# A change to a kernel

A Trainium2 kernel in raw Bass. Each change is traced through the code before it is run; then its result is given, and at the end why.

## The inputs

From the reference program:

~~~python
D_MODEL = 1024
BATCH = 1
SEQ = 256
DEPTH = 1
MIX_WIDTH = D_MODEL
MLA_WIDTH = MIX_WIDTH // 2
RET_WIDTH = MIX_WIDTH - MLA_WIDTH
MLA_HEADS = 4
MLA_NOPE_DIM = 128
MLA_ROPE_DIM = 64
MLA_QK_DIM = MLA_NOPE_DIM + MLA_ROPE_DIM
MLA_V_DIM = MLA_WIDTH // MLA_HEADS
MLA_Q_RANK = 256
MLA_KV_RANK = 128
Q_BLOCK = 128
RET_HEADS = 4
RET_HEAD_DIM = RET_WIDTH // RET_HEADS
RET_CHUNK = 128
MEM_TOKENS = 256
CROSS_HEADS = 4
CROSS_HEAD_DIM = D_MODEL // CROSS_HEADS
N_GROUPS = 4
EXPERTS_PER_GROUP = 8
N_EXPERTS = N_GROUPS * EXPERTS_PER_GROUP
TOP_K = 2
EXPERT_FF = 256
ROPE_BASE = 10000.0
EPS = 1e-6
NEG_INF = -1e30
IN_SPLITS = (MLA_Q_RANK, MLA_KV_RANK, MLA_ROPE_DIM, RET_WIDTH, RET_WIDTH, RET_WIDTH, RET_WIDTH)
IN_COLS = sum(IN_SPLITS)
D_RNN = D_MODEL
RG_HEADS = 4
RG_BLOCK = D_RNN // RG_HEADS
RG_C = 8.0
CONV4_WIDTH = 4
D_CONV = D_MODEL
CONV3_WIDTH = 3
D_FF = ((8 * D_MODEL + 3 * 256 - 1) // (3 * 256)) * 256
PLE_DIM = 256
W_IN = sum(IN_SPLITS_2)
def setup_inputs(seed=0):
    out = dict(first_inputs(seed))
    for name, value in second_inputs(seed + 1).items():
        if name != "x":
            out[name + "_2"] = value
    return out
def setup_inputs(seed=0):
    import zlib
    import numpy as np
    out = dict(_drawn_inputs(seed))
    spreads = {}
    factors = {'mla_q_norm_g': 7.698,
     'mla_kv_norm_g': 8.0,
     'mla_q_qk_g': 8.0,
     'mla_k_qk_g': 8.0,
     'ret_gn_g': 12.741,
     'cross_norm_g': 8.0,
     'mem_norm_g': 4.609,
     'cross_q_qk_g': 4.7,
     'cross_k_qk_g': 5.085,
     'b_rg_r_2': 200.0,
     'b_rg_i_2': 200.0,
     'g_ple_2': 200.0,
     'moe_norm_g': 8.0,
     'router_b_group': 8.0,
     'router_b_expert': 8.0,
     'g_mix_2': 8.0,
     'conv4_b_2': 64.0,
     'w_rg_r_2': 64.0,
     'w_rg_i_2': 38.0,
     'lru_lambda_2': 50.064,
     'g_ffn_2': 47.667,
     'p_2': 8.0,
     'conv4_w_2': 8.0,
     'w_ple_gate_2': 8.0,
     'w_ple_2': 8.0}
    for name, (base, spread) in spreads.items():
        noise = np.random.default_rng([zlib.crc32(name.encode()), seed]).standard_normal(out[name].shape)
        drawn = base * np.exp(spread * noise) if base else spread * noise
        out[name] = __import__('jax').numpy.asarray(drawn.astype(out[name].dtype))
    for name, factor in factors.items():
        out[name] = (out[name] * factor).astype(out[name].dtype)
    return out
~~~

## The kernel

This version passes the check below. Parts that the changes do not touch are left out, as marked.

~~~python
from contextlib import ExitStack
import numpy as np
import concourse.bass as bass
from concourse import mybir
F32 = mybir.dt.float32
F32R = mybir.dt.float32r
I32 = mybir.dt.int32
ALU = mybir.AluOpType
ACT = mybir.ActivationFunctionType
AX = mybir.AxisListType.X
P = 128
D = 1024
T = 2
KD = D // P
EPS = 1e-6
SLOT = 2048
RING = 3
HEADS = 4
NOPE, ROPE, QK = 128, 64, 192
CROSS = 256
GROUPS, PER_GROUP = 4, 8
# ... lines 22 to 24 left out
STEPS_FFN = D_FF // FF
# ... lines 26 to 41 left out
    first = np.broadcast_to(np.arange(PER_GROUP, 0, -1), (P, PER_GROUP))
# ... lines 43 to 59 left out
def program(nc, a, out, ctx):
# ... lines 61 to 63 left out
    def sem(name):
        if name not in sems:
            sems[name] = ctx.enter_context(nc.semaphore(name))
        return sems[name]
    bank = [ctx.enter_context(nc.psum_tensor(f"bank{b}", [P, 512], F32)) for b in range(8)]
    stage = sb("stage", [P, RING, SLOT])
    w_hi = sb("w_hi", [P, RING, SLOT], F32R)
    w_lo = sb("w_lo", [P, RING, SLOT], F32R)
    x = sb("x", [P, T, D])
    xs = sb("xs", [P, T, D])
    xT_hi = sb("xT_hi", [P, KD, 2 * P], F32R)
    xT_lo = sb("xT_lo", [P, KD, 2 * P], F32R)
    aT_hi = sb("aT_hi", [P, 2, 2 * P], F32R)
    aT_lo = sb("aT_lo", [P, 2, 2 * P], F32R)
    cT_hi = sb("cT_hi", [P, 3, 2 * P], F32R)
    cT_lo = sb("cT_lo", [P, 3, 2 * P], F32R)
# ... lines 80 to 88 left out
    MEM_G, ATTN_G, CROSS_G, MOE_G, MIX_G, FFN_G, PLE_G = range(7)
# ... lines 90 to 110 left out
    sums, inverse, rstd, half_rstd = (sb(n, [P, T]) for n in ("sums", "inverse", "rstd", "half_rstd"))
# ... lines 112 to 114 left out
    head_sums, head_inv, head_rstd = (sb(n, [P, 16]) for n in ("head_sums", "head_inv", "head_rstd"))
# ... lines 116 to 136 left out
        at = taken[0]
# ... lines 138 to 146 left out
    q_cross = share1.rearrange("p (t n) -> p t n", t=T)
# ... lines 148 to 150 left out
    v_mla = part(T * 512).rearrange("p (t h d) -> p t h d", t=T, h=HEADS)
# ... lines 152 to 162 left out
    qT_n, qT_r, kT_n, kT_r = (turned[:, n * 1024:(n + 1) * 1024].rearrange("p (h t) -> p h t", h=HEADS) for n in range(4))
# ... lines 164 to 198 left out
    embed, ple_gate = sb("embed", [P, T, D]), sb("ple_gate", [P, T, D])
# ... lines 200 to 203 left out
    before = []
    for c in range(4):
        before += [columns(w_kv, 512 * c, 512, h) for h in range(2)]
    U_LAT = len(before)
# ... lines 208 to 216 left out
    U_OUT = len(before)
    U_CQ, U_CO = U_OUT + 4, U_OUT + 8
# ... lines 219 to 229 left out
    FFN_BASE = U_FFN + 1
    U_GATE = FFN_BASE + 3 * STEPS_FFN
# ... lines 232 to 237 left out
    last = []
# ... lines 239 to 244 left out
    def count(u0, per=0, i=0):
        return i * per + u0 if per else u0
    def slot_uses(u0, per=0, i=0):
# ... lines 248 to 261 left out
    hi_ready, lo_ready, unit_done = main.hi_ready, main.lo_ready, main.unit_done
    def load_unit(sp, src, cols, u0, per=0, i=0, st=main):
# ... lines 264 to 267 left out
        dst = stage[:, s, 0:cols]
# ... lines 269 to 271 left out
    def load_both(sp, gate, up, u0, per=0, i=0, st=main):
# ... lines 273 to 277 left out
        for dst, src, landed in ((stage[:, s, 0:half], gate, st.landed), (stage[:, s, half:SLOT], up, st.up_landed)):
# ... lines 279 to 285 left out
    def split_hi(act, cols, u0, per=0, i=0, st=main, ups=None):
# ... lines 287 to 298 left out
    def split_lo(dve, cols, u0, per=0, i=0, st=main, both=False):
        s = u0 % RING
        half = cols // 2
        if both:
            dve.wait_ge(st.half_ready, count(u0 + 1, per, i))
            nc.vector.tensor_tensor(beside(w_lo, s, 0), of_both(s, 0), beside(w_hi, s, 0).bitcast(F32), ALU.subtract)
            dve.wait_ge(st.hi_ready, count(u0 + 1, per, i))
            nc.vector.tensor_tensor(beside(w_lo, s, 1), of_both(s, 1), beside(w_hi, s, 1).bitcast(F32),
                                    ALU.subtract).then_inc(st.lo_ready, 1)
            return
        dve.wait_ge(st.half_ready, count(u0 + 1, per, i))
        nc.vector.tensor_tensor(w_lo[:, s, 0:half], stage[:, s, 0:half], w_hi[:, s, 0:half].bitcast(F32), ALU.subtract)
        dve.wait_ge(st.hi_ready, count(u0 + 1, per, i))
        nc.vector.tensor_tensor(w_lo[:, s, half:cols], stage[:, s, half:cols], w_hi[:, s, half:cols].bitcast(F32),
                                ALU.subtract).then_inc(st.lo_ready, 1)
    products = (["mem_gain"] + [f"mem{n}" for n in range(4)] + ["vec", "gains"] + [f"kc{n}" for n in range(4)]
# ... lines 315 to 321 stand in the diff
                + [f"mix{n}" for n in range(4)]
# ... lines 323 to 336 left out
    def product(eng, name):
        b, g = where[name]
        eng.wait_ge(filled[b - 4], g + 1)
        return bank[b]
    def frees(ins, name):
        ins.then_inc(freed[where[name][0] - 4], 1)
    def been_read(eng, name):
        b, g = where[name]
        eng.wait_ge(freed[b - 4], g + 1)
# ... lines 346 to 377 left out
    (C_K, C_V, C_LAT, C_RQ, C_RK, C_RV, C_UQ, C_UKV, C_RG, C_OUT, C_CQ, C_CO, C_OUT2, C_GATE) = (
        0, 2, 4, 5, 6, 7, 8, 10, 12, 13, 15, 17, 19, 20)
    def pair(c):
        return bank[2 * (c % 2):2 * (c % 2) + 2]
    signalled = [c for c in range(C_CO) if not C_OUT <= c < C_CQ]
    def chunk_read(eng, c):
        eng.wait_ge(chunk_freed[c % 2], sum(d % 2 == c % 2 for d in signalled if d <= c))
    def flat3(v):
        return v.rearrange("p k t -> p (k t)")
    NORMS = ("mem", "attn", "crossq", "moe", "mix", "ffn", "ple", "final")
    ROW_SUMS = ("kc", "lat", "k", "q", "qc")
    ROW_ROOTS = ("kc", "lat", "k", "gn", "q", "qc")
    def nth(names, name):
        return names.index(name) + 1
# ... lines 392 to 394 left out
    def high_ready(eng, name, n):
        eng.wait_ge(sem("xT_hi"), 4 * TURNED.index(name) + nth(TURN_ORDER.get(name, range(4)), n))
    def at_k(name, k):
        return (k + 4) % KD if name in SHIFTED else k
    def copy_half(eng, name, j, dst, scale):
# ... lines 400 to 406 stand in the diff
        if groups > 1:
            with eng.Fori(0, groups - 1) as g:
# ... lines 409 to 429 left out
        tt, ts, stt = nc.vector.tensor_tensor, nc.vector.tensor_scalar, nc.vector.scalar_tensor_tensor
# ... lines 431 to 438 left out
        def first_of_largest(dst, src, best, n, signal=None):
# ... lines 440 to 506 left out
    def _(sp):
        for t in range(T):
            sp.dma_start(xs[:, t], a["mem"][0, P * t:P * t + P]).then_inc(sem(f"mem_loaded{t}"), 16)
# ... lines 510 to 514 left out
        def swiglu_loads(both_of, down_of, base, steps, st=main, before_steps=None):
# ... lines 516 to 521 left out
            def step(i, per=3):
                n = 0 if per else 3 * i
                both(i + 1, 0, base + n + 2, per, i)
                both(i + 1, 1, base + n + 3, per, i)
                load_unit(sp, down_of(i), 2048, base + n + 4, per, i, st)
# ... lines 527 to 569 left out
        for n, unit in enumerate(last):
            load_unit(sp, *unit, U_GATE + n)
# ... lines 572 to 585 stand in the diff
        nc.gpsimd.memset(one_col[:], 1.0).then_inc(sem("ones_set"), 1)
# ... lines 587 to 592 stand in the diff
        pool.dma_start(p_in[:], a["p_2"][0, 0].rearrange("(t p) n -> p t n", p=P)).then_inc(sem("last_loaded"), 16)
# ... lines 594 to 596 left out
    def _(act):
        for dst, src in first_loads:
            act.dma_start(dst, src).then_inc(sem("first_loaded"), 16)
        chain = [0]
        def then(ins):
            chain[0] += 1
            ins.then_inc(sem("act_chain"), 1)
            act.wait_ge(sem("act_chain"), chain[0])
# ... lines 605 to 607 left out
        def splits_to(u):
            while split[0] < u:
                split_hi(act, cols_of(split[0]), split[0], ups=first_ups.get(split[0]))
                split[0] += 1
        def root(dst, src, inverse_ready, n=1):
            act.wait_ge(sem(inverse_ready), n)
            return nc.scalar.activation(dst, src, ACT.Sqrt)
        def warm_up(func):
            then(nc.scalar.activation(warm[:], one_col[:], func))
# ... lines 617 to 619 left out
            nc.scalar.activation(junk[:, 0], src[:, 0], ACT.Square, accum_out=sums[:, 0:1]).then_inc(sem("norm_sums"), 1)
# ... lines 621 to 623 left out
            act.wait_ge(sem("norm_rstd"), n)
# ... lines 625 to 628 left out
        def high_parts(name, gain, pairs=range(4)):
            for n in pairs:
                b = product(act, f"{name}{n}")
                to = at_k(name, 2 * n)
                if gain is None:
                    ins = nc.scalar.activation(flat3(xT_hi[:, to:to + 2]), b[:, :], ACT.Copy)
                else:
                    for j in range(2):
                        k = 2 * n + j
                        ins = nc.scalar.activation(xT_hi[:, to + j], b[:, 256 * j:256 * j + 256], ACT.Copy, scale=norm_g[:, gain, k:k + 1])
                ins.then_inc(sem("xT_hi"), 1)
# ... lines 640 to 647 left out
            ins.then_inc(sem("row_sums"), 1)
        def copy_to(dst, name, rows=P, **kw):
# ... lines 650 to 655 left out
        act.wait_ge(sem("ones_set"), 1)
# ... lines 657 to 665 left out
        def tables():
# ... lines 667 to 678 left out
            nc.scalar.activation(r_hi[:], r_w[:], ACT.Copy).then_inc(sem("router_hi"), 1)
        for c in range(2):
            splits_to(2 * c + 4)
            act.wait_ge(unit_done, 2 * c + 2)
            for t in range(T):
                ins = nc.scalar.activation(k_cross[:, t, 512 * c:512 * c + 512], pair(C_K + c)[t][:, :], ACT.Copy,
                                           scale=rstd[:, t:t + 1])
            ins.then_inc(chunk_freed[(C_K + c) % 2], 1)
        chunk_read(act, C_K)
        chunk_read(act, C_K + 1)
        head_squares(lambda m: k_cross[:, m // 4, 256 * (m % 4):256 * (m % 4) + 256], 8, 256, 0, flat3(xs[:]))
# ... lines 690 to 695 stand in the diff
                                           scale=rstd[:, t:t + 1])
            ins.then_inc(chunk_freed[(C_V + c) % 2], 1)
            if c == 0:
                tables()
                for n in range(4):
                    for j in range(2):
# ... lines 702 to 709 stand in the diff
        act.wait_ge(unit_done, U_LAT + 2)
        for t in range(T):
            ins = nc.scalar.activation(latent[:, t], pair(C_LAT)[t][:, 0:448], ACT.Copy, scale=rstd[:, t:t + 1])
        ins.then_inc(chunk_freed[C_LAT % 2], 1)
# ... lines 714 to 719 left out
        ins.then_inc(sem("row_sums"), 1)
        root(lat_rstd[:], lat_inv[:], "row_inverse", nth(ROW_ROOTS, "lat")).then_inc(sem("row_rstd"), 1)
        def wide_copy(c, u, dst, name=None):
# ... lines 723 to 730 left out
        ins.then_inc(sem("cT_hi"), 1)
# ... lines 732 to 737 left out
        act.wait_ge(unit_done, U_UQ + 1)
# ... lines 739 to 744 left out
            frees(copy_to(r_qT[:, 2 * n:2 * n + 2], f"rq{n}"), f"rq{n}")
# ... lines 746 to 763 stand in the diff
                name = "qk"[w] + "nr"[positions] + str(n)
# ... lines 765 to 773 left out
        turned_copies(0, qT_r, positions=True)
# ... lines 775 to 777 left out
        turned_copies(1, kT_r, positions=True)
# ... lines 779 to 799 left out
        squares(x, xs, [("x_attn", 2)])
        splits_to(U_CQ + 3)
# ... lines 802 to 810 stand in the diff
            return ins
        def turned_queries(n):
            for j in range(2):
                ins = copy_half(act, f"qc{n}", j, q_crossT[:, 2 * n + j], cqk_g[:, 0, j:j + 1])
            frees(ins, f"qc{n}")
# ... lines 816 to 825 left out
# ... lines 826 to 839 stand in the diff
# ... lines 840 to 853 left out
        for t in range(T):
            nc.scalar.activation(xs_hi[:, t], x[:, t], ACT.Copy, scale=rstd[:, t:t + 1]).then_inc(sem("xs_hi"), 1)
# ... lines 856 to 862 left out
        def swiglu(name, base, steps, scale_of):
            def tanhs(e):
# ... lines 865 to 873 stand in the diff
                split_hi(act, SLOT, base + 2, 3, i, ups=ffn_ups(base + 2, i + 1))
                tanhs(i)
                split_hi(act, SLOT, base + 3, 3, i, ups=ffn_ups(base + 3, i + 1))
                high(i)
                if first:
                    for c in range(2):
                        for t in range(T):
                            nc.scalar.activation(embed[:, t, 512 * c:512 * c + 512], bank[2 * c + t][:, :],
                                                 ACT.Copy).then_inc(sem("embed_copied"), 1)
            step(0, first=True)
            with act.Fori(1, steps - 1) as i:
                step(i)
# ... lines 886 to 893 stand in the diff
                gain = gather_g[:, k:k + 1]
                ins = nc.scalar.activation(xg_hi[:, k], part_bank(k)[:, 0:P], ACT.Copy, scale=gain)
# ... lines 896 to 899 left out
            nc.scalar.activation(slot_gates[:, 0:PER_GROUP * groups], bank[7][:, 0:PER_GROUP * groups],
                                 ACT.Copy).then_inc(sem(name + "_slot_gates"), 1)
            def tanh_high(g, j, next_up):
                act.wait_ge(st.unit_done, g * PER_TURN + (up_unit(base, j) + 1))
# ... lines 904 to 910 left out
                nc.scalar.activation(flat3(aT_hi[:])[:, 0:FF], bank[7][:, 0:FF], ACT.Copy).then_inc(sem(name + "_aT_hi"), 1)
# ... lines 912 to 1013 left out
        copy_to(aT_hi[:], "pT").then_inc(sem("pT_hi"), 1)
        act.wait_ge(sem("norm_half"), NORMS.index("ffn") + 1)
# ... lines 1016 to 1020 left out
        splits_to(U_GATE + 3)
        high_parts("ple", PLE_G, (2, 3))
# ... lines 1023 to 1053 stand in the diff
        def then(ins):
            chain[0] += 1
            ins.then_inc(sem("dve_chain"), 1)
            dve.wait_ge(sem("dve_chain"), chain[0])
        split = [0]
        def splits_to(u):
            while split[0] < u:
                split_lo(dve, cols_of(split[0]), split[0], both=split[0] in (U_MOE, U_MOE + 1, U_FFN, U_FFN + 1))
                split[0] += 1
        tt, ts, stt = nc.vector.tensor_tensor, nc.vector.tensor_scalar, nc.vector.scalar_tensor_tensor
# ... lines 1064 to 1070 left out
        def low_parts(name, gain, pairs=range(4)):
            for n in pairs:
                high_ready(dve, name, n)
                b = bank[where[f"{name}{n}"][0]]
                to = at_k(name, 2 * n)
                if gain is None:
                    ins = tt(flat3(xT_lo[:, to:to + 2]), b[:, :], flat3(xT_hi[:, to:to + 2]).bitcast(F32), ALU.subtract)
                else:
                    for j in range(2):
                        k = 2 * n + j
                        ins = low_half(f"{name}{n}", j, xT_lo[:, to + j], xT_hi[:, to + j], norm_g[:, gain, k:k + 1])
                frees(ins, f"{name}{n}")
# ... lines 1083 to 1088 left out
            dve.wait_ge(sem("norm_rstd"), NORMS.index(name) + 1)
# ... lines 1090 to 1094 left out
        def rope(src, dst, lo, hi, ta, tb, heads=HEADS):
# ... lines 1096 to 1131 left out
        splits_to(U_LAT)
# ... lines 1133 to 1141 stand in the diff
        ts(lat_inv[:, 0:2], lat_sums[:, 0:2], 1.0 / 256, EPS, ALU.mult, ALU.add)
        then(ts(lat_inv[:, 2:4], lat_sums[:, 2:4], 1.0 / 128, EPS, ALU.mult, ALU.add))
        nc.vector.reciprocal(lat_inv[:], lat_inv[:]).then_inc(sem("row_inverse"), 1)
        dve.wait_ge(sem("row_rstd"), nth(ROW_ROOTS, "lat"))
# ... lines 1146 to 1150 left out
        dve.wait_ge(sem("cT_hi"), 1)
# ... lines 1152 to 1154 left out
        dve.wait_ge(sem("cT_hi"), 2)
# ... lines 1156 to 1170 left out
        then(rope(k_gained, k_turned, 0, 32, shared(4), shared(5), heads=1))
# ... lines 1172 to 1222 left out
            tt(xs[:, t, 512:1024], xs[:, t, 512:1024], r_gate[:, t], ALU.mult).then_inc(sem("cat_scaled"), 1)
# ... lines 1224 to 1265 left out
        def turned_queries(n):
            b = product(dve, f"qc{n}")
            for j in range(2):
                ins = ts(q_crossT[:, 2 * n + j], b[:, 256 * j:256 * j + 256], cqk_g[:, 0, j:j + 1], None, ALU.mult)
            frees(ins, f"qc{n}")
# ... lines 1271 to 1280 left out
        def cross_inverse(p):
            for t in range(T):
                been_read(dve, f"cs{p}{t}")
# ... lines 1284 to 1296 stand in the diff
        cross_out(0, 0)
# ... lines 1298 to 1329 left out
        for t in range(T):
            dve.wait_ge(sem("xs_hi"), t + 1)
            stt(xs_lo[:, t], x[:, t], rstd[:, t:t + 1], xs_hi[:, t].bitcast(F32), ALU.mult, ALU.subtract).then_inc(sem("xs_lo"), 1)
        routing(dve, then)
        def swiglu(name, base, steps, gate_of):
            def hiddens(e):
# ... lines 1336 to 1338 left out
                for t in range(T):
# ... lines 1340 to 1348 stand in the diff
                split_lo(dve, SLOT, base + 2, 3, i, both=True)
                hiddens(i)
                split_lo(dve, SLOT, base + 3, 3, i, both=True)
                low(i)
            step(0, first=True)
            with dve.Fori(1, steps - 1) as i:
                step(i)
# ... lines 1356 to 1363 stand in the diff
                tt(dst, dst, bank[n][:, :], ALU.add).then_inc(sem(signal), 1)
        def experts(name, st, base, groups, signal, before_sums=None):
# ... lines 1366 to 1387 left out
                dve.wait_ge(sem(name + "_aT_hi"), eighths(g, j + 1))
                tt(flat3(aT_lo[:])[:, 0:FF], bank[7][:, 0:FF], flat3(aT_hi[:])[:, 0:FF].bitcast(F32),
                   ALU.subtract).then_inc(sem(name + "_aT_lo"), 1)
# ... lines 1391 to 1400 left out
            def step(g, j):
                if j:
                    split_lo(dve, SLOT, up_unit(base, j) + 1, PER_TURN, g, st)
                split_lo(dve, SLOT, gate_unit(base, j + 1), PER_TURN, g, st, both=True)
                hidden_low(g, j, True)
                if j == PER_GROUP:
                    sums(g)
                if j == PER_GROUP + 1:
                    add(g)
# ... lines 1410 to 1545 left out
        dve.wait_ge(unit_done, U_GATE)
# ... lines 1547 to 1549 left out
        low_parts("ple", PLE_G, (2, 3))
        halves("ple")
# ... lines 1552 to 1567 stand in the diff
        def result(c, t):
# ... lines 1569 to 1589 stand in the diff
        def three(o, k_hi, k_lo, v_hi, v_lo, start, stop):
            mm(o, k_hi, v_hi, start=start, stop=False)
            mm(o, k_hi, v_lo, start=False, stop=False)
            return mm(o, k_lo, v_hi, start=False, stop=stop)
        def transpose(o, src):
            return nc.tensor.transpose(o, src, ident)
        def chunk_free(c):
            if c >= 2:
                chunk_read(pe, c - 2)
        def wide_unit(u, c, h, cols, th, tl, xt=None, last=None, before={}):
# ... lines 1600 to 1616 left out
        def wide(c, u, cols=512, xt=None, th=xT_hi, tl=xT_lo, free=True):
            if free:
                chunk_free(c)
            for h in range(2):
                wide_unit(u + h, c, h, cols, th, tl, xt)
        def turn(name, src, waits, pairs=range(4)):
            for s, n in waits:
                pe.wait_ge(sem(s), n)
            view = src[:].rearrange("p t (k q) -> p t k q", k=KD)
            for n in pairs:
                b = to_fill(pe, f"{name}{n}")
                for j in range(2):
                    for t in range(T):
                        ins = transpose(b[:, 256 * j + P * t:256 * j + P * t + P], view[:, t, 2 * n + j])
                fills(ins, f"{name}{n}")
# ... lines 1632 to 1640 left out
        b = to_fill(pe, "mem_gain")
# ... lines 1642 to 1648 stand in the diff
                fills(nc.tensor.transpose(b[:, 0:VEC_ROWS], vec_in[:], ident[0:VEC_ROWS, 0:VEC_ROWS]), "vec")
                b = to_fill(pe, "gains")
# ... lines 1651 to 1658 stand in the diff
        for k in range(2):
# ... lines 1660 to 1672 left out
        for c in range(2):
            chunk_free(C_UQ + c)
            for k in range(2):
                for t in range(T):
                    at = 768 * k + 384 * c
# ... lines 1678 to 1706 left out
        wide_unit(U_RG, C_RG, 0, 512, xT_hi, xT_lo, last=lambda: turn_tiles("qn", lambda h, t: q_mla[:, t, h, 0:NOPE]))
# ... lines 1708 to 1721 left out
        wide_unit(U_RG + 1, C_RG, 1, 512, xT_hi, xT_lo,
                  before={1: lambda: turn_tiles("kr", lambda h, t: qk_r[1][:, t, h])})
        for name in ("qn", "qr", "kn", "kr"):
            for n in range(2):
# ... lines 1726 to 1732 stand in the diff
        fills(ins, "s0")
        for n in (1, 2):
            b = to_fill(pe, f"s{n}")
# ... lines 1736 to 1742 stand in the diff
            pe.wait_ge(sem("exped"), 4 + 2 * n)
# ... lines 1744 to 1747 left out
        def self_values():
            for n in range(3):
                been_read(pe, f"pT{n}")
            for t in range(T):
                b = to_fill(pe, f"o{t}")
                for h in range(HEADS):
                    for k in range(t + 1):
                        at = P * h if t == 0 else 512 + 256 * h + P * k
# ... lines 1756 to 1831 left out
        wide_unit(U_CO + 3, C_CO + 1, 1, 512, xT_hi, xT_lo, "catc",
                  last=lambda: turn("moe", x, [("x_cross", 1)], (0, 1)))
        pe.wait_ge(sem("router_lo"), 1)
        for half in range(2):
# ... lines 1836 to 1838 left out
            for k in range(4 * half, 4 * half + 4):
                if k % 2 == 0:
                    been_read(pe, f"moe{k // 2}")
                kk = at_k("moe", k)
# ... lines 1843 to 1846 left out
        for t in range(T):
# ... lines 1848 to 1854 stand in the diff
        mm(b[:, GROUPS:2 * GROUPS], earlier, hot[1], start=True, stop=False)
        mm(b[:, GROUPS:2 * GROUPS], ones[:], hot[0], start=False, stop=True)
# ... lines 1857 to 1888 left out
            def down(g, j, u0):
                pe.wait_ge(st.lo_ready, g * PER_TURN + (u0 + 1) if u0 != last_down(base, groups) else u0 + 1)
                pe.wait_ge(sem(name + "_aT_lo"), eighths(g, j + 1))
                s = u0 % RING
                for k in range(2):
                    for c in range(2):
                        at = D * k + 512 * c
                        ins = three(bank[4 + c][:, :], flat3(aT_hi[:])[:, P * k:P * k + P], flat3(aT_lo[:])[:, P * k:P * k + P],
                                    w_hi[:, s, at:at + 512], w_lo[:, s, at:at + 512],
                                    start=j % PER_GROUP == 0 and k == 0, stop=j % PER_GROUP == LAST and k == 1)
                ins.then_inc(st.unit_done, 1)
            def turn_hidden(g, j):
                pe.wait_ge(sem(name + "_hidden"), eighths(g, j + 1))
                view = hidden[:, 0].rearrange("p (q k) -> p k q", k=2)
                for k in range(2):
                    ins = transpose(bank[7][:, P * k:P * k + P], view[:, k])
                ins.then_inc(sem(name + "_turned"), 1)
# ... lines 1906 to 1920 left out
            def step(g, j):
                gate_up(g, j)
                if j == PER_GROUP + 1:
                    bring_back(g)
                if j:
                    down(g, j - 1, up_unit(base, j) + 1)
                turn_hidden(g, j)
                if j == 0:
                    for n in range(groups):
                        for t in range(T):
                            at = 256 * (n % 2) + P * t
                            ins = transpose(bank[2 + n // 2][:, at:at + P], slot_of[:, t, P * n:P * n + P].bitcast(F32))
                        if n % 2 or groups == 1:
                            ins.then_inc(sem(name + "_sel_turned"), 1)
# ... lines 1935 to 1945 left out
        def swiglu(name, base, steps):
            def columns_of(half, u0, per, i, last=None):
                pe.wait_ge(lo_ready, count(u0 + 1, per, i))
                s = u0 % RING
                for k in range(4):
                    kk = 4 * half + k
# ... lines 1952 to 1955 left out
                    for t in range(T):
                        ins = three(bank[4 + t][:, :], xT_hi[:, kk, P * t:P * t + P], xT_lo[:, kk, P * t:P * t + P],
# ... lines 1958 to 1975 stand in the diff
                        ins.then_inc(sem("down_half"), 1)
                ins.then_inc(unit_done, 1)
            def turn_hidden(e):
                pe.wait_ge(sem(name + "_hidden"), e * 2 + 2)
                view = hidden[:].rearrange("p t (q k) -> p t k q", k=2)
                for k in range(2):
                    for t in range(T):
                        ins = transpose(bank[6][:, 256 * k + P * t:256 * k + P * t + P], view[:, t, k])
                ins.then_inc(sem(name + "_turned"), 1)
            columns_of(0, U_FFN, 0, 0, last=lambda: turn("ffn", x, [("x_rnn", 2)], (2, 3)))
# ... lines 1986 to 2000 stand in the diff
            been_read(pe, f"mix{n}")
        pe.wait_ge(sem("x_moe"), 4)
        with pe.Fori(0, HEADS) as h:
            def features(j, b):
                pe.wait_ge(lo_ready, h * UNITS_HEAD + (U_HEADS + j + 1))
                s = (U_HEADS + j) % RING
                for f in range(2):
                    for k in range(KD):
                        at = 256 * k + P * f
# ... lines 2010 to 2047 left out
        def embed_product():
            been_read(pe, "pT")
            pe.wait_ge(lo_ready, U_PLE + 1)
            s = U_PLE % RING
            for c in range(2):
                for k in range(2):
                    for t in range(T):
                        at = D * k + 512 * c
                        ins = three(bank[2 * c + t][:, :], aT_hi[:, k, P * t:P * t + P], aT_lo[:, k, P * t:P * t + P],
                                    w_hi[:, s, at:at + 512], w_lo[:, s, at:at + 512], start=k == 0, stop=k == 1)
            ins.then_inc(unit_done, 1)
# ... lines 2059 to 2073 stand in the diff
        "g_mix_2 w_in_2 conv4_w_2 conv4_b_2 w_rg_r_2 b_rg_r_2 w_rg_i_2 b_rg_i_2 lru_lambda_2 conv3_w_2 w_out_2 "
        "g_ffn_2 w_gate_up_2 w_down_2 g_ple_2 w_ple_gate_2 w_ple_2 g_final_2").split()
def kernel(**inputs):
# ... lines 2077 to 2088 left out
    result = nc.dram_tensor("out_0_dram", (1, T * P, D), _mybir.dt.float32, kind="ExternalOutput").ap()
# ... lines 2090 to 2092 left out
~~~

## The check

Each version is built for the chip and then run in the instruction-level simulator with its race detector on. The run must end, and the outputs must be finite and agree with the reference within bounds. A version can fail by a data race, a semaphore race, a deadlock, NaN or inf, wrong values, a read of memory that it has not written, or a refusal by the build. The simulator fills memory that was never written with NaN and refuses most reads of bytes that still belong to an earlier tile. The race detector takes semaphore waits and drains, with what follows from them, as order. Queue order serves between TensorE's matmuls and transposes, except in the row-tile case below; on another engine it does not order a compute instruction's write after an earlier compute instruction's read, whatever the distance. It also counts as data races, when nothing orders them, two engines on one PSUM bank and 32-partition quadrant, reads included; two matmuls from different row tiles of one tiling mode into one bank and quadrant; and two Pool instructions in which different Q7 cores both read or both write the same 16 partitions, the cores being counted from each operand's start partition. A wait on an engine's compute instruction covers its earlier compute instructions. Most reads of SBUF or PSUM bytes last written under another tensor's name are refused, padding included.

## Change 1, to the kernel above

~~~diff
--- before.py
+++ after.py
@@ -315,7 +315,7 @@
                 + [f"attn{n}" for n in range(4)]
                 + ["cq", "ckv", "rq0", "rq1", "rk0", "rk1", "rs0", "rs1", "rs2"]
                 + ["qn0", "qn1", "ro0", "ro1", ("qr0", 4), ("qr1", 5), ("kn0", 4), ("kn1", 5), ("kr0", 4), ("kr1", 5)]
-                + ["s0", "s1", "s2", "cat2", "cat3", "pT0", "pT1", "pT2", "o0", "o1", "cat0", "cat1"]
+                + ["s0", "s1", "cat2", "cat3", "s2", "pT0", "pT1", "pT2", "o0", "o1", "cat0", "cat1"]
                 + [f"crossq{n}" for n in range(4)]
                 + ["qc0", "qc1", "cs00", "cs01", "qc2", "qc3", "cs10", "cp00", "cp01", "cs11", "co00", "co01", "cp10", "cp11"]
                 + ["catc0", "catc1", "co10", "co11", "catc2", "catc3", "moe0", "moe1", "router", "moe2", "moe3", "logits", "rank"]
@@ -400,7 +400,7 @@
         b = product(eng, name)
         return nc.scalar.activation(dst, b[:, 256 * j:256 * j + 256], ACT.Copy, scale=scale)
     def up_done(base, e):
-        return base + 2 if isinstance(e, int) and e == 0 else e * 3 + (base + 1)
+        return base + 1 if isinstance(e, int) and e == 0 else e * 3 + (base + 1)
     def expert_steps(eng, groups, step, tail):
         step(0, 0)
         step(0, 1)
@@ -572,14 +572,14 @@
         def store(t, c):
             at = slice(512 * c, 512 * c + 512)
             sp.dma_start(out[0].rearrange("(t p) d -> p t d", p=P)[:, t, at], embed[:, t, at]).then_inc(sem("stored"), 16)
+        sp.wait_ge(sem("result_half"), 1)
+        store(0, 0)
         sp.wait_ge(sem("result"), 1)
-        store(0, 0)
+        store(0, 1)
         sp.wait_ge(sem("result"), 2)
-        store(0, 1)
-        sp.wait_ge(sem("result"), 3)
+        store(1, 0)
+        sp.wait_ge(sem("result_half"), 2)
         store(1, 1)
-        sp.wait_ge(sem("result_half"), 1)
-        store(1, 0)
         sp.wait_ge(sem("stored"), 16 * 4)
     @block.gpsimd
     def _(pool):
@@ -587,6 +587,10 @@
         pool.wait_ge(sem("mem_loaded1"), 16)
         for dst, src in small_loads:
             pool.dma_start(dst, src).then_inc(sem("constants_loaded"), 16)
+        product(pool, "rs2")
+        nc.gpsimd.memset(qT_r[ROPE:P], 0.0)
+        pool.wait_ge(sem("row_sums"), nth(ROW_SUMS, "q"))
+        nc.gpsimd.memset(kT_r[ROPE:P], 0.0).then_inc(sem("ones_set"), 1)
         pool.wait_ge(sem("x_cross"), 2)
         nc.gpsimd.memset(ones[:], 1.0).then_inc(sem("ones_set"), 1)
         pool.wait_ge(sem("mix_scaled"), T)
@@ -690,6 +694,9 @@
         root(head_rstd[:, 0:8], head_inv[:, 0:8], "row_inverse", nth(ROW_ROOTS, "kc")).then_inc(sem("row_rstd"), 1)
         for c in range(2):
             splits_to(2 * c + 8)
+            if c:
+                high_parts("attn", ATTN_G, (0, 1))
+                splits_to(U_LAT + 2)
             act.wait_ge(unit_done, 2 * c + 6)
             for t in range(T):
                 ins = nc.scalar.activation(v_cross[:, t, 512 * c:512 * c + 512], pair(C_V + c)[t][:, :], ACT.Copy,
@@ -702,8 +709,7 @@
                         ins = copy_half(act, f"kc{n}", j, k_crossT[:, 2 * n + j], cqk_g[:, 1, j:j + 1])
                     frees(ins, f"kc{n}")
                 squares(x, xs, [("x_loaded", 16)])
-        splits_to(U_LAT + 2)
-        high_parts("attn", ATTN_G)
+        high_parts("attn", ATTN_G, (2, 3))
         chunk_read(act, C_V + 1)
         roots("attn")
         splits_to(U_LAT + 4)
@@ -746,18 +752,19 @@
         for n in range(2):
             frees(copy_to(r_kT[:, 2 * n:2 * n + 2], f"rk{n}"), f"rk{n}")
         act.wait_ge(unit_done, U_UKV + 1)
-        def keys_values(w, dst):
-            for c in range(2):
+        def keys_values(w, dst, chunks=range(2)):
+            for c in chunks:
                 for t in range(T):
                     src = pair(C_UKV + c)[t][:, :].rearrange("p (h w d) -> p h w d", h=2, w=2)[:, :, w]
                     ins = nc.scalar.activation(dst[:, t, 2 * c:2 * c + 2], src, ACT.Copy)
                 ins.then_inc(chunk_freed[(C_UKV + c) % 2] if w else sem("k_copied"), 1)
         keys_values(0, k_mla[:, :, :, 0:NOPE])
+        keys_values(1, v_mla, (0,))
         act.wait_ge(sem("k_copied"), 2)
         act.wait_ge(sem("k_pe_placed"), 1)
         head_squares(lambda m: k_mla[:, m // 4, m % 4], 8, QK, 8, turned[:, 2048:])
         root(head_rstd[:, 8:16], head_inv[:, 8:16], "row_inverse", nth(ROW_ROOTS, "k")).then_inc(sem("row_rstd"), 1)
-        keys_values(1, v_mla)
+        keys_values(1, v_mla, (1,))
         splits_to(U_RG + 2)
         def turned_copies(w, dst, positions=False):
             for n in range(2):
@@ -802,9 +809,9 @@
         high_parts("crossq", CROSS_G, (2, 3))
         roots("crossq")
         splits_to(U_CQ + 4)
-        def query_squares(p):
+        def query_squares(p, tiles=range(T)):
             chunk_read(act, C_CQ + p)
-            for t in range(T):
+            for t in tiles:
                 for h in (2 * p, 2 * p + 1):
                     ins = nc.scalar.activation(xs[:, t, 256 * h:256 * h + 256], q_cross[:, t, 256 * h:256 * h + 256], ACT.Square,
                                                accum_out=head_sums[:, 4 * t + h:4 * t + h + 1])
@@ -826,14 +833,14 @@
         wide_copy(C_CQ, U_CQ + 2, q_cross[:, :, 0:512])
         query_squares(0)
         turned_queries(0)
-        splits_to(U_CO + 1)
         wide_copy(C_CQ + 1, U_CQ + 3, q_cross[:, :, 512:1024])
-        turned_queries(2)
-        query_squares(1).then_inc(sem("row_sums"), 1)
+        query_squares(1, (0,)).then_inc(sem("row_sums"), 1)
         root(head_rstd[:, 0:8], head_inv[:, 0:8], "row_inverse", nth(ROW_ROOTS, "qc")).then_inc(sem("row_rstd"), 1)
         warm_up(ACT.Exp)
         cross_exps(0, 0)
+        turned_queries(2)
         cross_exps(0, 1)
+        splits_to(U_CO + 1)
         probs(0, 0)
         probs(0, 1)
         cross_exps(1, 0)
@@ -865,9 +872,9 @@
                 act.wait_ge(unit_done, up_done(base, e))
                 for t in range(T):
                     nc.scalar.activation(silu_t[:, t], bank[4 + t][:, 0:FF], ACT.Tanh, scale=scale_of(t)).then_inc(sem(name + "_tanh"), 1)
-            def high(e):
+            def high(e, to=aT_hi):
                 act.wait_ge(sem(name + "_turned"), e + 1)
-                nc.scalar.activation(aT_hi[:].rearrange("p k t -> p (k t)"), bank[6][:, :], ACT.Copy).then_inc(sem(name + "_aT_hi"), 1)
+                nc.scalar.activation(flat3(to[:, 0:2]), bank[6][:, :], ACT.Copy).then_inc(sem(name + "_aT_hi"), 1)
             def step(i, first=False):
                 if not first:
                     split_hi(act, SLOT, base + 1, 3, i)
@@ -886,8 +893,8 @@
             split_hi(act, SLOT, base + 1 + 3 * (steps - 1))
             split_hi(act, SLOT, base + 3 * steps - 1)
             tanhs(steps - 1)
+            high(steps - 1, cT_hi)
             split_hi(act, SLOT, U_GATE)
-            high(steps - 1)
         def experts(name, st, base, groups, before_sums=None):
             for k in range(KD):
                 act.wait_ge(sem(name + "_gathered"), k + 1)
@@ -1023,31 +1030,36 @@
         roots("ple")
         splits_to(U_END)
         act.wait_ge(sem("norm_half"), NORMS.index("ple") + 1)
+        warm_up(ACT.Tanh)
         def gate(c, t):
+            act.wait_ge(sem("gate_tile"), 2 * t + c + 1)
             nc.scalar.activation(ple_gate[:, t, 512 * c:512 * c + 512], bank[2 * c + t][:, :], ACT.Tanh,
                                  scale=half_rstd[:, t:t + 1]).then_inc(sem("ple_tanh"), 1)
         def result_squares(c, t):
-            act.wait_ge(sem("x_ple"), 2 * c + t + 1)
+            act.wait_ge(sem("x_ple"), 2 * t + c + 1)
             nc.scalar.activation(xs[:, t, 512 * c:512 * c + 512], x[:, t, 512 * c:512 * c + 512], ACT.Square,
                                  accum_out=result_sums[:, t, c:c + 1]).then_inc(sem("norm_sums"), 1)
-        act.wait_ge(unit_done, U_GATE + 3)
+        def result(c, t):
+            at = slice(512 * c, 512 * c + 512)
+            nc.scalar.activation(embed[:, t, at], embed[:, t, at], ACT.Copy, scale=rstd[:, t:t + 1]).then_inc(sem("result_half"), 1)
         gate(0, 0)
-        gate(0, 1)
         result_squares(0, 0)
-        result_squares(0, 1)
-        act.wait_ge(sem("gate_tile"), 1)
         gate(1, 0)
         result_squares(1, 0)
-        act.wait_ge(unit_done, U_GATE + 4)
+        gate(0, 1)
+        result_squares(0, 1)
         gate(1, 1)
         warm_up(ACT.Sqrt)
         n = nth(NORMS, "final")
         root(rstd[:, 0:1], inverse[:, 0:1], "norm_inverse", n).then_inc(sem("norm_rstd"), 1)
         result_squares(1, 1)
+        act.wait_ge(sem("norm_rstd"), n)
+        act.wait_ge(sem("scaled_result"), 1)
+        result(0, 0)
         root(rstd[:, 1:2], inverse[:, 1:2], "norm_inverse", n + 1).then_inc(sem("norm_rstd"), 1)
         act.wait_ge(sem("norm_rstd"), n + 1)
-        act.wait_ge(sem("scaled_result"), 3)
-        nc.scalar.activation(embed[:, 1, 0:512], embed[:, 1, 0:512], ACT.Copy, scale=rstd[:, 1:2]).then_inc(sem("result_half"), 1)
+        act.wait_ge(sem("scaled_result"), 4)
+        result(1, 1)
     @block.vector
     def _(dve):
         chain = [0]
@@ -1133,9 +1145,9 @@
         dve.wait_ge(sem("angles_abs"), 1)
         ts(angle[:, 2], angle[:, 1], -1.0, float(np.float32(np.pi / 2)), ALU.mult, ALU.add).then_inc(sem("angles"), 1)
         stats(x, xs, [("x_loaded", 16)], "attn")
-        splits_to(U_LAT + 1)
+        low_parts("attn", ATTN_G, (0, 1))
         splits_to(U_LAT + 2)
-        low_parts("attn", ATTN_G)
+        low_parts("attn", ATTN_G, (2, 3))
         halves("attn")
         splits_to(U_LAT + 4)
         dve.wait_ge(sem("row_sums"), nth(ROW_SUMS, "lat"))
@@ -1284,13 +1296,19 @@
             sums_, inv_ = (v[:, 0:8].rearrange("p (t h) -> p t h", t=T)[:, :, 2 * p:2 * p + 2] for v in (exp_sum, exp_inv))
             then(nc.vector.reciprocal(inv_, sums_))
         turned_queries(1)
-        splits_to(U_CO + 1)
-        turned_queries(3)
+        chunk_read(dve, C_CQ + 1)
+        for h in (2, 3):
+            at = slice(256 * h, 256 * h + 256)
+            ins = nc.vector.tensor_tensor_reduce(xs[:, 1, at], q_cross[:, 1, at], q_cross[:, 1, at], 1.0, 0.0, ALU.mult, ALU.add,
+                                                 head_sums[:, 4 + h:5 + h])
+        then(ins)
         inverse_of(head_inv[:, 0:8], head_sums[:, 0:8], CROSS, "row_sums", nth(ROW_SUMS, "qc"), "row_inverse")
         dve.wait_ge(sem("row_rstd"), nth(ROW_ROOTS, "qc"))
         then(ts(q_scale[:], head_rstd[:, 0:8], CROSS ** -0.5, None, ALU.mult))
         cross_top(0, 0)
         cross_top(0, 1)
+        turned_queries(3)
+        splits_to(U_CO + 1)
         cross_top(1, 0)
         cross_inverse(0)
         cross_top(1, 1)
@@ -1340,9 +1358,9 @@
                     dve.wait_ge(sem(name + "_silu"), e * 2 + (t + 1))
                     stt(hidden[:, t], bank[4 + t][:, FF:2 * FF], gate_of(t, e), silu_g[:, t], ALU.mult, ALU.mult)\
                         .then_inc(sem(name + "_hidden"), 1)
-            def low(e):
+            def low(e, to=aT_lo, hi=aT_hi):
                 dve.wait_ge(sem(name + "_aT_hi"), e + 1)
-                tt(flat3(aT_lo[:]), bank[6][:, :], flat3(aT_hi[:]).bitcast(F32), ALU.subtract).then_inc(sem(name + "_aT_lo"), 1)
+                tt(flat3(to[:, 0:2]), bank[6][:, :], flat3(hi[:, 0:2]).bitcast(F32), ALU.subtract).then_inc(sem(name + "_aT_lo"), 1)
             def step(i, first=False):
                 if not first:
                     split_lo(dve, SLOT, base + 1, 3, i)
@@ -1356,8 +1374,8 @@
             split_lo(dve, SLOT, base + 1 + 3 * (steps - 1))
             hiddens(steps - 1)
             split_lo(dve, SLOT, base + 3 * steps - 1)
+            low(steps - 1, cT_lo, cT_hi)
             split_lo(dve, SLOT, U_GATE)
-            low(steps - 1)
         def add_down(c, signal):
             for n in (2 * c, 2 * c + 1):
                 dst = x[:, n % 2, 512 * (n // 2):512 * (n // 2) + 512]
@@ -1552,16 +1570,16 @@
         splits_to(U_END)
         dve.wait_ge(sem("last_loaded"), 32)
         def gated(c, t):
-            dve.wait_ge(sem("ple_tanh"), 2 * c + t + 1)
+            dve.wait_ge(sem("ple_tanh"), 2 * t + c + 1)
             g, e, dst = (v[:, t, 512 * c:512 * c + 512] for v in (ple_gate, embed, x))
             then(stt(g, g, 1.0, e, ALU.add, ALU.mult))
             stt(dst, g, 0.5, dst, ALU.mult, ALU.add).then_inc(sem("x_ple"), 1)
         def result_gain(c, t):
-            dve.wait_ge(sem("x_ple"), 2 * c + t + 1)
+            dve.wait_ge(sem("x_ple"), 2 * t + c + 1)
             at = slice(512 * c, 512 * c + 512)
             tt(embed[:, t, at], x[:, t, at], fin_g[:, at], ALU.mult).then_inc(sem("scaled_result"), 1)
         def result_inverse(t):
-            dve.wait_ge(sem("norm_sums"), len(NORMS) - 1 + 3 + t)
+            dve.wait_ge(sem("norm_sums"), len(NORMS) - 1 + 2 * t + 2)
             then(tt(sums[:, t:t + 1], result_sums[:, t, 0:1], result_sums[:, t, 1:2], ALU.add))
             then(ts(inverse[:, t:t + 1], sums[:, t:t + 1], 1.0 / D, EPS, ALU.mult, ALU.add))
             nc.vector.reciprocal(inverse[:, t:t + 1], inverse[:, t:t + 1]).then_inc(sem("norm_inverse"), 1)
@@ -1569,21 +1587,20 @@
             at = slice(512 * c, 512 * c + 512)
             ts(embed[:, t, at], embed[:, t, at], rstd[:, t:t + 1], None, ALU.mult).then_inc(sem("result"), 1)
         gated(0, 0)
-        gated(0, 1)
         result_gain(0, 0)
-        result_gain(0, 1)
         gated(1, 0)
         result_gain(1, 0)
+        gated(0, 1)
         result_inverse(0)
+        result_gain(0, 1)
         gated(1, 1)
         result_gain(1, 1)
         result_inverse(1)
         dve.wait_ge(sem("norm_rstd"), len(NORMS))
         dve.wait_ge(sem("scaled_result"), 4)
-        result(0, 0)
         result(1, 0)
         dve.wait_ge(sem("norm_rstd"), len(NORMS) + 1)
-        result(1, 1)
+        result(0, 1)
     @block.tensor
     def _(pe):
         mm = nc.tensor.matmul
@@ -1642,7 +1659,13 @@
         fills(nc.tensor.transpose(b[:, 0:KD], mem_gain_in, ident[0:KD, 0:KD]), "mem_gain")
         turn("mem", xs, [("mem_loaded0", 16), ("mem_loaded1", 16)])
         for c in range(4):
-            wide(C_K + c, 2 * c, xt="mem")
+            if c < 3:
+                wide(C_K + c, 2 * c, xt="mem")
+            else:
+                chunk_free(C_K + c)
+                wide_unit(2 * c, C_K + c, 0, 512, xT_hi, xT_lo, "mem")
+                wide_unit(2 * c + 1, C_K + c, 1, 512, xT_hi, xT_lo, "mem",
+                          before={1: lambda: turn("attn", x, [("x_loaded", 16)], (0, 1))})
             if c == 2:
                 pe.wait_ge(sem("constants_loaded"), 16 * len(small_loads))
                 b = to_fill(pe, "vec")
@@ -1651,8 +1674,9 @@
                 fills(nc.tensor.transpose(b[:, 0:6 * KD], gain_in, ident[0:6 * KD, 0:6 * KD]), "gains")
                 pe.wait_ge(sem("row_scaled"), 1)
                 turn_tiles("kc", lambda j, t: k_cross[:, t, P * j:P * j + P], 4)
-        turn("attn", x, [("x_loaded", 16)])
-        wide(C_LAT, U_LAT, 448, xt="attn")
+        chunk_free(C_LAT)
+        wide_unit(U_LAT, C_LAT, 0, 448, xT_hi, xT_lo, "attn", last=lambda: turn("attn", x, [], (2, 3)))
+        wide_unit(U_LAT + 1, C_LAT, 1, 448, xT_hi, xT_lo, "attn")
         wide(C_RQ, U_RQ)
         pe.wait_ge(sem("row_scaled"), 2)
         b = to_fill(pe, "cq")
@@ -1726,7 +1750,8 @@
                 been_read(pe, f"{name}{n}")
         def score(o, h, q, keys):
             mm(o, qT_n[:, h, q], kT_n[:, h, keys], start=True, stop=False)
-            return mm(o, qT_r[0:ROPE, h, q], kT_r[0:ROPE, h, keys], start=False, stop=True)
+            return mm(o, qT_r[:, h, q], kT_r[:, h, keys], start=False, stop=True)
+        pe.wait_ge(sem("ones_set"), 2)
         b = to_fill(pe, "s0")
         for h in range(HEADS):
             ins = score(b[:, P * h:P * h + P], h, slice(0, P), slice(0, P))
@@ -1736,7 +1761,8 @@
             for j in range(2):
                 ins = score(b[:, 256 * j:256 * j + 256], 2 * (n - 1) + j, slice(P, 2 * P), slice(0, 2 * P))
             fills(ins, f"s{n}")
-        turn("cat", xs, [("cat_scaled", T)], (2, 3))
+            if n == 1:
+                turn("cat", xs, [("cat_scaled", T)], (2, 3))
         chunk_free(C_OUT)
         wide_unit(U_OUT, C_OUT, 1, 512, xT_hi, xT_lo, "cat")
         for n in range(3):
@@ -1848,7 +1874,7 @@
             ins = nc.tensor.transpose(b[:, CHOICES * t:CHOICES * t + CHOICES], logitsT[:, P * t:P * t + P], ident[0:CHOICES, 0:CHOICES])
         fills(ins, "logits")
         pe.wait_ge(sem("group_chosen"), 1)
-        pe.wait_ge(sem("ones_set"), 2)
+        pe.wait_ge(sem("ones_set"), 3)
         b = to_fill(pe, "rank")
         hot = [route[:, 2, GROUPS * t:GROUPS * t + GROUPS] for t in range(T)]
         mm(b[:, 0:GROUPS], earlier, hot[0], start=True, stop=True)
@@ -1958,18 +1984,21 @@
                                     w_hi[:, s, 512 * k:512 * k + 512], w_lo[:, s, 512 * k:512 * k + 512],
                                     start=kk == 0, stop=kk == KD - 1)
                 ins.then_inc(unit_done, 1)
-            def down(e, u0, per, i, first=False, last_step=False):
+            def down(e, u0, per, i, first=False, last_step=False, between=None):
                 pe.wait_ge(lo_ready, count(u0 + 1, per, i))
                 pe.wait_ge(sem(name + "_aT_lo"), e + 1)
                 s = u0 % RING
+                th, tl = (cT_hi, cT_lo) if last_step else (aT_hi, aT_lo)
                 if first:
                     pe.wait_ge(sem("embed_copied"), 4)
                 for c, k in ((0, 0), (0, 1), (1, 0), (1, 1)):
+                    if between is not None and (c, k) == (1, 0):
+                        between()
                     if last_step and (c, k) == (1, 1):
                         turn("ple", x, [("x_ffn", 2)], (0, 1))
                     for t in range(T):
                         at = D * k + 512 * c
-                        ins = three(bank[2 * c + t][:, :], aT_hi[:, k, P * t:P * t + P], aT_lo[:, k, P * t:P * t + P],
+                        ins = three(bank[2 * c + t][:, :], th[:, k, P * t:P * t + P], tl[:, k, P * t:P * t + P],
                                     w_hi[:, s, at:at + 512], w_lo[:, s, at:at + 512],
                                     start=first and k == 0, stop=last_step and k == 1)
                     if last_step and (c, k) == (0, 1):
@@ -1986,15 +2015,19 @@
             columns_of(1, U_FFN + 1, 0, 0, last=turn_embed)
             embed_product()
             turn_hidden(0)
-            def step(i, first=False):
+            def step(i, first=False, final=False):
                 pe.wait_ge(sem(name + "_hidden"), i * 2)
                 columns_of(0, base - 1, 3, i)
                 columns_of(1, base, 3, i)
-                down(i - 1, base + 1, 3, i, first=first)
-                turn_hidden(i)
+                if final:
+                    down(i - 1, base + 1, 3, i, between=lambda: turn_hidden(i))
+                else:
+                    down(i - 1, base + 1, 3, i, first=first)
+                    turn_hidden(i)
             step(1, first=True)
-            with pe.Fori(2, steps) as i:
+            with pe.Fori(2, steps - 1) as i:
                 step(i)
+            step(steps - 1, final=True)
             down(steps - 1, base + 3 * steps - 1, 0, 0, last_step=True)
         turn("mix", xs, [("mix_scaled", T)])
         for n in range(4):
@@ -2059,15 +2092,17 @@
         swiglu("ffn", FFN_BASE, STEPS_FFN)
         wide_unit(U_GATE, C_GATE, 0, 512, xT_hi, xT_lo, "ple", last=lambda: turn("ple", x, [("x_ffn", 4)], (2, 3)))
         wide_unit(U_GATE + 1, C_GATE + 1, 0, 512, xT_hi, xT_lo, "ple")
-        wide_unit(U_GATE + 2, C_GATE, 1, 512, xT_hi, xT_lo, "ple")
-        u = U_GATE + 3
-        pe.wait_ge(lo_ready, u + 1)
+        for n in (2, 3):
+            been_read(pe, f"ple{n}")
         for t in range(T):
-            for k in range(4):
-                kk, at = 4 + k, 512 * k
-                ins = three(pair(C_GATE + 1)[t][:, :], xT_hi[:, kk, P * t:P * t + P], xT_lo[:, kk, P * t:P * t + P],
-                            w_hi[:, u % RING, at:at + 512], w_lo[:, u % RING, at:at + 512], start=False, stop=k == 3)
-            ins.then_inc(sem("gate_tile") if t == 0 else unit_done, 1)
+            for c in range(2):
+                u = U_GATE + 2 + c
+                pe.wait_ge(lo_ready, u + 1)
+                for k in range(4):
+                    kk, at = 4 + k, 512 * k
+                    ins = three(pair(C_GATE + c)[t][:, :], xT_hi[:, kk, P * t:P * t + P], xT_lo[:, kk, P * t:P * t + P],
+                                w_hi[:, u % RING, at:at + 512], w_lo[:, u % RING, at:at + 512], start=False, stop=k == 3)
+                ins.then_inc(sem("gate_tile"), 1)
 _INS = ("x mem positions attn_norm_g w_in mla_q_norm_g mla_w_uq mla_kv_norm_g mla_w_ukv mla_q_qk_g mla_k_qk_g "
         "ret_gn_g w_out cross_norm_g mem_norm_g cross_w_q cross_w_kv cross_q_qk_g cross_k_qk_g cross_w_o moe_norm_g "
         "router_w_group router_b_group router_w_expert router_b_expert expert_w_gate expert_w_up expert_w_down p_2 "
~~~

### Trace

1. Hunks in order.
   - `products`: s2 moves behind cat2, cat3 (banks 4-7).
   - `up_done`: `base + 2` becomes `base + 1` for e=0.
   - SP stores: new order and semaphores (`result`, `result_half`).
   - Pool: memsets of `qT_r[ROPE:P]` and `kT_r[ROPE:P]`; one more `ones_set`.
   - ACT: attn pairs 0,1 earlier; `keys_values` per chunk; `query_squares` for chosen tiles; `turned_queries(2)` and the U_CO split later; last FFN `high` into `cT_hi`; tail by t, then c.
   - DVE: attn low parts, two `tensor_tensor_reduce`, `low` into `cT_lo`, tail.
   - PE: attn turns inside units, 128-row scores, cat turn before s2, `between`, the peeled last FFN step, gate by tile.

2. Score order. Twelve names stay twelve, so later names keep their places. If the unseen assignment rotates, s2 takes s0's bank and cat2 takes the bank s2 had. PE fills s0, s1, cat2, cat3, s2, matching the list, so fill counts stay in order. Does the earlier `cat_scaled` wait deadlock? `cat_scaled` comes from DVE at the multiply by `r_gate`, whose printed inputs are `xs` and `r_gate`, and that line precedes the unprinted DVE stretch 1224 to 1265. Where DVE reads the scores is left out; nothing printed makes `cat_scaled` need s2. `wide_unit(U_OUT, ...)` still follows both turns.

3. `up_done` for e=0. Units U_FFN and U_FFN+1 leave `unit_done` at U_FFN+2 = base+1, and `embed_product` makes it base+2. Tanh reads banks 4 and 5, while the embed product writes banks 0-3. So base+1 is exact. Could `high(0)` overwrite `aT_hi` under the embed product? It waits `_turned` 1, from `turn_hidden(0)`, issued on PE after `embed_product()`; the Trainium skill's TensorE page says matmuls complete in program order. Embed copies of banks 0-3 follow `high(0)`, so they are covered too.
   For e=1 the formula gives base+4: PLE makes base+2, then two column units. It agrees.

4. Pool memsets. Both start at partition 64, so they use the same cores on the same partitions. Other Pool memsets start at 0, so are they ordered with these? `one_col` gives `ones_set` 1, on which ACT waits before the work leading to rs2; Pool waits for rs2's fill. The `ones` memset waits `x_cross` 2, which is downstream of PE's `ones_set` 2 wait. Counts: one_col 1, kT_r 2, ones 3; the rank wait was raised to 3.
   PE waits for 2 before s0, which covers the earlier qT_r memset. Old contents: k squares land in `turned[:, 2048:]`, 8*192 = 1536 columns, reaching 3583; kT_r is 3072 to 4095. The wait for "q" (4) is after "k" (3), so those squares are done. Where the q squares land, and who used qT_r before rs2, is left out; no printed line conflicts. Rows 64-127 become zero in `turned`, which the matmul reads, so the sum is unchanged.

5. attn early. Unit 7 calls `turn("attn", ..., (0, 1))` before its k=1, after unit 6 was issued. ACT then writes xT 0-3. Does unit 7 still read those? It is half 1 of mem, blocks 4-7, provided mem is not shifted; ACT's blocks are 0-3 provided attn is not shifted, and `wide(C_RQ, U_RQ)` consumes attn without a name, which fits unshifted storage. Unit 6 and earlier are covered by the fill wait.
   Deadlock? ACT at c=1 has split units 6 and 7, and DVE's `splits_to(U_LAT)` precedes its attn low parts. kc banks were freed at c=0. Units 8 and 9 reuse the slots of 5 and 6, done without attn. U_LAT needs attn0 and attn1 read: DVE does this before `splits_to(U_LAT + 2)`, needing only `xT_hi`. Then attn2 and attn3 are turned within U_LAT, after unit 7's reads of blocks 4-7. ACT reads banks 2,3 for C_V+1 while U_LAT writes banks 0,1. The list order of `attn{n}` stays the PE order. Where the attn gain reaches `norm_g` is left out; PE issues "gains" in c=2, before these turns.

6. `keys_values(1, v_mla, (0,))` now comes before the key squares. It reads banks whose unit ACT has waited for. `chunk_freed` still counts C_UKV, then C_UKV+1, each after the k read of that chunk. `v_mla` is a `part`; an earlier tenant of those bytes is left out.

7. Query squares. ACT's t=0 gives columns 2,3; DVE's t=1 gives `head_sums` 6,7, matching 4t+h. `chunk_read(dve, C_CQ + 1)` waits for ACT's copy. The xs halves differ by t. `then(ins)` covers both reduces before `inverse_of`, and `row_sums` 5 covers ACT's. One immediate pair (1.0, 0.0), multiply and add, SBUF operands in the same quadrant: legal in shape. The argument order cannot be tested against an unprinted builder.
   ACT then waits `row_inverse`; DVE reaches it after `turned_queries(1)`, whose qc1 needs nothing later from ACT. ACT does exps(0,0), turned 2, exps(0,1); DVE does top(0,0), top(0,1), turned 3. cs00 and cs01 precede qc2 in the list, so neither engine waits for the other backwards. U_CO's split still precedes the catc products that need it.

8. Peeled FFN step. D_FF = 2816; the loop is 2 to steps-2, then step(steps-1). `between` runs `turn_hidden` into bank 6 halfway through down(steps-2). Is bank 6 still being read? That down waited for `_aT_lo` = steps-1, so `low(steps-2)` finished, and `high` before it. Does hidden arrive? Its tanh needs `unit_done` base+3(steps-1)+1, met by the columns before this down, and DVE splits this down's unit before `hiddens`. `high` and `low` of the last step go to cT, so the second half of the running down keeps aT intact. cT is [P,3,256]; `[:, 0:2]` is 512 columns, equal to the bank. The last down picks cT, and its wait is steps. The lifted split order needs only slots of the column units, already done.

9. Gate on PE. Half 0 of both chunks runs with start; half 1 then accumulates into banks t and 2+t, with units U_GATE+2+c. `been_read` of ple2 and ple3 replaces the named wait; DVE frees after `high_ready`, so both parts exist. Raw 4+k agrees with the old last unit. `unit_done` no longer passes U_GATE+2; the printed waits for +3 and +4 are removed. U_GATE+3's slot needs only U_GATE done. `gate_tile` is 2t+c+1 on both sides, so no bank is read while written.

10. Tail. `ple_tanh` and `x_ple` count (0,0),(1,0),(0,1),(1,1) in (c,t), equal to 2t+c+1 on all engines. `norm_sums` starts at 7: t=0 is complete at 9, t=1 at 11, as `result_inverse` waits. ACT's root for t=0 waits `norm_inverse` 8, which DVE gives before gated(1,1); result_squares(1,1) comes after gate(1,1). No cycle. ACT scales (0,0) after `scaled_result` 1 and (1,1) after 4; DVE scales (1,0) and (0,1). SP: half 1 is tile 0 columns 0; `result` 1 is t=0, c=1; `result` 2 is t=1, c=0; half 2 is t=1, c=1. All match.
    `embed` is overwritten by the gain only after the `then` of the reading op. The tanh warm-up is chained.

11. Forecast. No printed line yields a fault. The riskiest new access is the score matmul's read of rows 64-127 of qT_r and kT_r, closed by `pe.wait_ge(sem("ones_set"), 2)`; the residual risk is unseen tenants of `turned` and `v_mla`, and the unseen score readers. The version is expected to pass.

Verdict before the run: it passes the check (chance of passing: 77 in 100).

### Result

The version passed the check. It also gave the right result on a Trainium2 chip.

## Why change 1 passed

A near version failed with a data race:

~~~text
RaceCondition: Single-core race (core 0)
WRITE(aT_hi) without proper synchronization with prior op READ(aT_hi) which is PE instruction #4774, but this WRITE is only synchronized with PE instructions through #4772.
Prior Instruction I-7338 :  PE Matmult out=[dt.float32@bank2_set:[[512, 128], [1, 512]]] in=[dt.float32r@w_lo_set+4608:[[6144, 128], [1, 512]], dt.float32r@aT_hi_set:[[512, 128], [1, 128]]] start_tensor_calc=False stop_tensor_calc=False tile_size=(128, 128) tile_position=(0, 0) 
[cut]
~~~

From that version to this one:

~~~diff
--- before.py
+++ after.py
@@ -873,7 +873,7 @@
                 for t in range(T):
                     nc.scalar.activation(silu_t[:, t], bank[4 + t][:, 0:FF], ACT.Tanh, scale=scale_of(t)).then_inc(sem(name + "_tanh"), 1)
-            def high(e):
+            def high(e, to=aT_hi):
                 act.wait_ge(sem(name + "_turned"), e + 1)
-                nc.scalar.activation(aT_hi[:].rearrange("p k t -> p (k t)"), bank[6][:, :], ACT.Copy).then_inc(sem(name + "_aT_hi"), 1)
+                nc.scalar.activation(flat3(to[:, 0:2]), bank[6][:, :], ACT.Copy).then_inc(sem(name + "_aT_hi"), 1)
             def step(i, first=False):
                 if not first:
@@ -894,5 +894,5 @@
             split_hi(act, SLOT, base + 3 * steps - 1)
             tanhs(steps - 1)
-            high(steps - 1)
+            high(steps - 1, cT_hi)
             split_hi(act, SLOT, U_GATE)
         def experts(name, st, base, groups, before_sums=None):
@@ -1359,7 +1359,7 @@
                     stt(hidden[:, t], bank[4 + t][:, FF:2 * FF], gate_of(t, e), silu_g[:, t], ALU.mult, ALU.mult)\
                         .then_inc(sem(name + "_hidden"), 1)
-            def low(e):
+            def low(e, to=aT_lo, hi=aT_hi):
                 dve.wait_ge(sem(name + "_aT_hi"), e + 1)
-                tt(flat3(aT_lo[:]), bank[6][:, :], flat3(aT_hi[:]).bitcast(F32), ALU.subtract).then_inc(sem(name + "_aT_lo"), 1)
+                tt(flat3(to[:, 0:2]), bank[6][:, :], flat3(hi[:, 0:2]).bitcast(F32), ALU.subtract).then_inc(sem(name + "_aT_lo"), 1)
             def step(i, first=False):
                 if not first:
@@ -1375,5 +1375,5 @@
             hiddens(steps - 1)
             split_lo(dve, SLOT, base + 3 * steps - 1)
-            low(steps - 1)
+            low(steps - 1, cT_lo, cT_hi)
             split_lo(dve, SLOT, U_GATE)
         def add_down(c, signal):
@@ -1989,4 +1989,5 @@
                 pe.wait_ge(sem(name + "_aT_lo"), e + 1)
                 s = u0 % RING
+                th, tl = (cT_hi, cT_lo) if last_step else (aT_hi, aT_lo)
                 if first:
                     pe.wait_ge(sem("embed_copied"), 4)
@@ -1998,5 +1999,5 @@
                     for t in range(T):
                         at = D * k + 512 * c
-                        ins = three(bank[2 * c + t][:, :], aT_hi[:, k, P * t:P * t + P], aT_lo[:, k, P * t:P * t + P],
+                        ins = three(bank[2 * c + t][:, :], th[:, k, P * t:P * t + P], tl[:, k, P * t:P * t + P],
                                     w_hi[:, s, at:at + 512], w_lo[:, s, at:at + 512],
                                     start=first and k == 0, stop=last_step and k == 1)
~~~

The easiest place to break is the peeled last FFN step. `down(i - 1, base + 1, 3, i, between=lambda: turn_hidden(i))` issues the last hidden turn between the c=0 and c=1 halves of a product that still reads `aT_hi` and `aT_lo`. ACT's `high` waits only for `_turned`, so it may run while the c=1 matmuls remain.

The near version wrote `aT_hi` there. Its message fits that half: `bank2` is 2*c+t for c=1, t=0; `w_lo_set+4608` is 2*2048+512, slot 2 with at=512, so c=1, k=0; the pair `aT_hi` with `w_lo` is the second matmul of `three`. The write was synchronized through #4772, likely the last transpose, while the read is #4774.

Here `high(steps - 1, cT_hi)` and `low(steps - 1, cT_lo, cT_hi)` write other buffers, and of the downs only the last reads them, through `th, tl = (cT_hi, cT_lo) if last_step else (aT_hi, aT_lo)`. Before this change `turn_hidden(i)` followed the whole down, so `_turned` covered every earlier read.

The deciding rule comes from the check: a wait on an engine's compute instruction covers its earlier compute instructions. The message shows that it does not cover later ones.

The trace in hindsight. The forecast was right. Step 8 decided it: it places the turn halfway through the running down and says writing the last step to cT "keeps aT intact", the fault the near run shows. The recounts hold: D_FF 2816, 512 columns in `cT_hi[:, 0:2]`, `norm_sums` 9 and 11, key squares up to column 3583. Steps 2, 4, 6 and 7 left doubts on unprinted lines: the score readers, earlier tenants of `turned` and `v_mla`, and the argument order of the reduce. The simulator's pass settles these for the check, and the right result on the chip settles the outcome for that run.

To carry over. When a transpose that signals another engine is moved into the middle of a product, list the operand reads issued after that signal and check that the signalled engine writes a different buffer, writes only blocks that those reads do not touch, or waits for a later increment.
